# A change to a kernel

A Trainium2 kernel in raw Bass. Each change is traced through the code before it is run; then its result is given, and at the end why.

## The inputs

From the reference program:

~~~python
D_MODEL = 1024
BATCH = 1
SEQ = 128
DEPTH = 2
DEC_BATCH = 1
DEC_SEQ = 256
PAST_LEN = 128
GRID_W = 64
N_EVEN = (DEPTH + 1) // 2
N_ODD = DEPTH // 2
H_A = 4
DK_A = D_MODEL // 16
DV_A = D_MODEL // 8
GK_RANK = 16
GATE_TEMP = 16.0
H_B = 4
DK_B = D_MODEL // 16
DV_B = D_MODEL // 8
CHUNK = 64
REC_SIZES = (H_A * DK_A, H_A * DK_A, H_A * DV_A, H_A * DV_A, H_B * DK_B, H_B * DK_B, H_B * DV_B, H_B * DV_B, 2 * GK_RANK, 4 * H_B)
REC_IN = sum(REC_SIZES)
REC_OUT = H_A * DV_A + H_B * DV_B
HY_ORDER = 2
HY_EMB = 33
HY_BANDS = (HY_EMB - 1) // 2
HY_FFN = 64
HY_TARGET = 1e-2
HY_FAST_PCT = 0.3
HY_SLOW_PCT = 1.5
HY_MAX_DECAY = abs(math.log(HY_TARGET)) / HY_FAST_PCT
HY_MIN_DECAY = abs(math.log(HY_TARGET)) / HY_SLOW_PCT
N_GROUPS = 4
EXP_PER_GROUP = 4
N_EXPERTS = N_GROUPS * EXP_PER_GROUP
TOP_K = 2
D_EXPERT = D_MODEL // 2
N_MOD = 6
POS_THETA = 10000.0
EPS = 1e-6
kernel_name = 'hybrid_prefix_diffusion_gla_mlstm_hyena_hmoe'
~~~

The reference program's inputs, by name, type and shape:

~~~text
x_prompt: float32 [1, 128, 1024]
x_sample: float32 [1, 256, 1024]
state_gla: float32 [1, 1, 2, 4, 64, 128]
state_mlstm_c: float32 [1, 1, 2, 4, 64, 128]
state_mlstm_n: float32 [1, 1, 2, 4, 64]
state_mlstm_m: float32 [1, 1, 2, 4]
c: float32 [1, 1024]
c_ctx: float32 [1024]
norm1_w: float32 [2, 1024]
norm2_w: float32 [2, 1024]
norm_f_w: float32 [1024]
ada_w: float32 [2, 1024, 6144]
ada_b: float32 [2, 6144]
rec_w_in: float32 [1, 1024, 3120]
gla_gk_w: float32 [1, 2, 16, 256]
gla_gk_b: float32 [1, 2, 256]
mlstm_gate_b: float32 [1, 2, 2, 4]
gla_norm_w: float32 [1, 128]
mlstm_norm_w: float32 [1, 128]
rec_w_out: float32 [1, 1024, 1024]
hy_w_in: float32 [1, 1024, 3072]
hy_conv_w: float32 [1, 3, 3072]
hy_f_w1: float32 [1, 33, 64]
hy_f_b1: float32 [1, 64]
hy_f_freq1: float32 [1, 64]
hy_f_w2: float32 [1, 64, 64]
hy_f_b2: float32 [1, 64]
hy_f_freq2: float32 [1, 64]
hy_f_w3: float32 [1, 64, 4096]
hy_f_bias: float32 [1, 2, 1024]
hy_w_out: float32 [1, 1024, 1024]
moe_w_group: float32 [2, 1024, 4]
moe_b_group: float32 [2, 4]
moe_w_router: float32 [2, 1024, 16]
moe_b_router: float32 [2, 16]
moe_w_gate: float32 [2, 16, 1024, 512]
moe_w_up: float32 [2, 16, 1024, 512]
moe_w_down: float32 [2, 16, 512, 1024]
~~~

## The kernel

This version passes the check below. Parts that the changes do not touch are left out, as marked.

~~~python
import math
from contextlib import ExitStack
import numpy as np
import concourse.bass as bass
from concourse import mybir
F32 = mybir.dt.float32
U32 = mybir.dt.uint32
I32 = mybir.dt.int32
ALU = mybir.AluOpType
ACT = mybir.ActivationFunctionType
AX = mybir.AxisListType
P = 128
D = 1024
DC = D // P
LP, LS = 128, 256
T = LP + LS
NT = T // P
SEQS = [(0, LP), (LP, T)]
H = 4
DK, DV = 64, 128
RANK = 16
NMOD = 6
NG, EPG = 4, 4
NE = NG * EPG
CAP = 96
NTILE = CAP // 32
OVF = 3
XROWS = NE * CAP + OVF * NE * P
DE = D // 2
# ... lines 30 to 35 left out
V_ALL = V_CONV + 72
# ... lines 37 to 45 left out
    rec = np.concatenate([nf, nf, zero, nf, nb, nb, zero, nb, le, ge], axis=1).astype(np.float32)
# ... lines 47 to 53 left out
    hy = np.concatenate([cp, sp_, cp.T / LP, sp_.T / LP, ce, se, co, so_, -co, -so_,
                         ce.T / LS, se.T / LS, co.T / LS, so_.T / LS], axis=1).astype(np.float32)
    order = np.concatenate([i, LP + 2 * i, LP + 2 * i + 1])
    def linspace(a, b, n):
        return np.linspace(np.float32(a), np.float32(b), n, dtype=np.float32)
# ... lines 59 to 70 left out
    pos = []
# ... lines 72 to 74 left out
    pos = np.concatenate(pos, axis=1).astype(np.float32)
    return dict(t_common=common, t_rec=rec, t_hy=hy, t_emb=np.ascontiguousarray(emb), t_decay=dec, t_pos=pos)
def build(nc, A, O):
    ctx = ExitStack()
    with ctx:
        def sb(name, shape, dt=F32):
            return ctx.enter_context(nc.sbuf_tensor(name, shape, dt))
        semaphores = {}
        def S(name):
            if name not in semaphores:
                semaphores[name] = ctx.enter_context(nc.semaphore(name))
            return semaphores[name]
        ring = sb("ring", [P, RING, SLOT])
        xT = sb("xT", [P, DC, T])
        uT = sb("uT", [P, DC, T])
        tc_ = sb("tab_common", [P, 3 * P + NT + 4 + 2 * NE])
        ident, strict, iota = tc_[:, 0:P], tc_[:, P:2 * P], tc_[:, 2 * P:3 * P]
# ... lines 92 to 94 left out
        ones = sb("ones", [P, P])
        eps = sb("eps", [P, 1])
        vecT = sb("vecT", [P, V_ALL])
        silc = sb("silc", [P, DC, 32])
        zeros = sb("zeros", [P, 512])
        ada = sb("ada", [P, 2, NMOD * DC, 2])
        flag = sb("flag", [P, 1])[:].bitcast(I32)
# ... lines 102 to 113 stand in the diff
            def get(self, n, high=False, parts=P):
                if high:
                    a, self.high = self.high, self.high + n
                    assert self.high <= 2 * SLOT, self.high
                    return ring[0:parts, 4:6, :].rearrange("p a b -> p (a b)")[:, a:a + n]
                a, self.at = self.at, self.at + n
                assert self.at <= WORK, self.at
                return work[0:parts, a:a + n]
# ... lines 122 to 124 left out
        def claim(key, bank=None, keep=()):
            if bank is None:
                while turn[0] % 8 in keep:
                    turn[0] += 1
                bank = turn[0] % 8
                turn[0] += 1
            bank_uses[bank] += 1
            jobs[key] = (bank, bank_uses[bank], 0)
            return bank
# ... lines 134 to 143 left out
        def bank(key):
            return ps[jobs[key][0]]
        def opened(eng, key, it=0):
            b, use, per = jobs[key]
            if isinstance(it, int) and use - 1 + it * per == 0:
                return
            eng.wait_ge(bank_free[b], it * per + (use - 1))
        def full(eng, key, it=0):
            b, use, per = jobs[key]
            eng.wait_ge(bank_full[b], it * per + use)
        def done(ins, key):
            ins.then_inc(bank_full[jobs[key][0]], 1)
        def free(ins, key):
            ins.then_inc(bank_free[jobs[key][0]], 1)
        claim("vec", 7)
        ADA_BANK = 6
        def claim_ada(l, pair):
            claim(("adam", l, pair), ADA_BANK)
            claim(("adac", l, pair), ADA_BANK)
        for j in range(NT):
# ... lines 164 to 169 stand in the diff
                claim_ada(l, pair)
        held = (ADA_BANK,)
# ... lines 172 to 203 left out
        for j in range(NT):
# ... lines 205 to 228 stand in the diff
                for h in range(2):
                    body.append(((l, u, "X", h), 6 + h))
# ... lines 231 to 255 left out
        for st in range(4):
# ... lines 257 to 264 left out
            if st == 3:
                for m in range(4):
# ... lines 267 to 275 stand in the diff
                claim(("out", j, hf))
# ... lines 277 to 281 left out
        def add_load(key, slot, src, last, wait=None):
            slot_uses[slot] += 1
            loads[key] = (slot, slot_uses[slot], 0)
            order.append(("load", slot, src, last, wait))
        def ada_src(l, j):
            pair, two = j // 4, j % 4
            return A["ada_w"][l].rearrange("(k p) n -> p k n", p=P)[:, 2 * two:2 * two + 2, pair * 2048:(pair + 1) * 2048]
        def add_ada(l, j, slot):
            last = ("adam", l, j // 4) if j % 4 == 3 else ("ada_halves", 9 * l + 3 * (j // 4) + j % 4 + 1)
            add_load(("ada", l, j), slot, ada_src(l, j), last)
        def add_rec(n, slot):
            j, last = REC_ORDER[n]
            add_load(("rec", j), slot, cols(A["rec_w_in"][0], j), last)
        REC_ORDER = [(0, ("qka", 3)), (3, ("qkb", 3)), (1, ("va", 2)), (4, ("vb", 2)), (2, ("ra", 2)), (5, ("ob", 2))]
# ... lines 296 to 337 left out
        adar = work[:, 18800:18800 + 512]
# ... lines 339 to 344 left out
        a.at = 0
        B_ = a.get(4 * T).rearrange("p (m t) -> p m t", m=4)
# ... lines 347 to 387 left out
        msq = a.get(DC * T).rearrange("p (k t) -> p k t", k=DC)
        a.at = 0
        stage = a.get(2 * NT * D)
        utok = a.get(NT * D).rearrange("p (j d) -> p j d", j=NT)
        ug = a.get(2 * D).rearrange("p (u d) -> p u d", u=2)
        a.at = 18436
        lg = a.get(NT * 20).rearrange("p (j c) -> p j c", j=NT)
        R4 = [a.get(NT * 4).rearrange("p (j c) -> p j c", j=NT) for _ in range(12)]
        R1 = [a.get(NT) for _ in range(10)]
        R5 = [a.get(NT * 5).rearrange("p (j c) -> p j c", j=NT) for _ in range(2)]
# ... lines 398 to 404 stand in the diff
        hh = b.get(2 * P).rearrange("p (u n) -> p u n", u=2)
# ... lines 406 to 444 left out
        def mod(l, part, m, v):
            return ada[:, l, part * DC + m, v:v + 1]
        def bc(ap, shape):
            return ap.to_broadcast(shape)
        def x_ready(eng, name, m):
            if name in ("moe0", "moe1"):
                evacuated(eng, ("ro" if name == "moe0" else "ho", m))
            else:
                for j in range(NT):
# ... lines 454 to 463 stand in the diff
            ins.then_inc(S("u_chunks"), 1)
        def evacuated(eng, key, it=0):
            b, use, per = jobs[key]
            eng.wait_ge(bank_free[b], it * per + use)
        REC_SMALL = 2 + 6 + 3 + 12
        squares = {"rec": sq, "moe0": msq, "hy": hsq, "moe1": msq, "fin": hsq}
        MODV = {"rec": (0, 0), "moe0": (0, 3), "hy": (1, 0), "moe1": (1, 3)}
        NVEC = {"rec": V_N1, "moe0": V_N2, "hy": V_N1 + DC, "moe1": V_N2 + DC, "fin": V_NF}
        block = ctx.enter_context(nc.Block())
        @block.sync
        def _(sp):
            slot_last = [None] * RING
            last_expert = NE // 2 - 1
            def load(item):
                _, slot, src, last, _ = item
# ... lines 479 to 484 left out
                if src.shape[0] == P:
                    dst = ring[:, slot, :].rearrange("p (k n) -> p k n", k=src.shape[1])
                else:
                    dst = ring[0:src.shape[0], slot, :]
# ... lines 489 to 579 left out
        def _(pool):
# ... lines 581 to 639 left out
            for d in range(2):
# ... lines 641 to 644 left out
                at = (LP - 1, 0)[d]
                pool.wait_ge(S("m_rows"), 1)
                pool.dma_start(O[5][0, 0, d].rearrange("(h o) -> h o", o=1), g36[32 * d:32 * d + 4, 2, at:at + 1]).then_inc(S("states_stored"), 16)
# ... lines 648 to 655 left out
            ):
                pool.dma_start(dst, src).then_inc(S("hy_small_loaded"), 16)
            pool.dma_start(thy, A["t_hy"]).then_inc(S("dft_loaded"), 16)
            pool.dma_start(dcy, A["t_decay"].rearrange("(j p) n -> p j n", p=P)).then_inc(S("decay_loaded"), 16)
            pool.memset(h2T[64:65, :], 0.0).then_inc(S("h2_row"), 1)
# ... lines 661 to 670 stand in the diff
                for j in range(NT):
                    for q in range(2):
# ... lines 673 to 679 stand in the diff
                    pool.dma_start(ug[0:CAP, u, :], x_dram[e * CAP:(e + 1) * CAP, :]).then_inc(S(f"rows{u}_loaded"), 16)
                def token_rows(written):
                    for u in range(2):
                        pool.wait_ge(S(f"y{u}_stored"), 4 * 16 * (NE // 2) * (l + 1))
                    for j in range(NT):
                        for q in range(2):
                            pool.indirect_dma_start(cmb[:, q, j, :], None, written,
                                                    bass.IndirectOffsetOnAxis(ap=ridx[:, j, q:q + 1], axis=0)).then_inc(S(f"token_rows_{j}"), 16)
                pool.wait_ge(S("overflow_flag"), l + 1)
                over = pool.value_load(flag[0:1, 0:1], min_val=0, max_val=T)
                with pool.If(over > CAP):
                    for n in range(2 * NE * OVF):
                        pool.dma_start(x_dram[NE * CAP + 64 * n:NE * CAP + 64 * n + 64, :].rearrange("p (h n) -> p h n", h=2),
                                       bc(zeros[0:64].unsqueeze(1), [64, 2, 512])).then_inc(S(f"over{l}_cleared"), 16)
                    pool.wait_ge(S(f"over{l}_cleared"), 16 * 2 * NE * OVF)
                    for j in range(NT):
                        for q in range(2):
                            pool.indirect_dma_start(x_dram, bass.IndirectOffsetOnAxis(ap=ridx[:, j, q:q + 1], axis=0),
                                                    utok[:, j, :], None).then_inc(S(f"over{l}_scattered"), 16)
                    pool.wait_ge(S(f"over{l}_scattered"), 16 * 2 * NT)
                    pool.nop().then_inc(S(f"over{l}_x_ready"), 1)
                    pool.wait_ge(S(f"over{l}_y_stored"), 16 * NE * OVF + 16)
                    token_rows(y_dram)
# ... lines 703 to 708 stand in the diff
                pool.tensor_tensor(Pr[:, :, 0, :], Pr[:, :, 0, :], Pi[:, :, 1, :], ALU.subtract).then_inc(S("y_re"), 1)
# ... lines 710 to 712 left out
                for q in (4, 5):
# ... lines 714 to 719 stand in the diff
            nchain = [0]
            def chain(ins):
                nchain[0] += 1
                ins.then_inc(S("act_chain"), 1)
                act.wait_ge(S("act_chain"), nchain[0])
# ... lines 725 to 734 left out
            ):
                act.dma_start(dst, src).then_inc(S("vec_rows_loaded"), 16)
# ... lines 737 to 740 left out
            def ada_rows(l, pair):
# ... lines 742 to 748 stand in the diff
            def square_part(name, m):
                x_ready(act, name, m)
                act.activation(squares[name][:, m, :], xT[:, m, :], ACT.Square).then_inc(S("squares"), 1)
# ... lines 752 to 754 left out
            def root(name):
                full(act, ("ss", name))
                act.wait_ge(S("eps_set"), 1)
                free(act.activation(rstd[:], bank(("ss", name))[:, 0:T], ACT.Sqrt, bias=eps[:, 0:1], scale=1.0 / D), ("ss", name))
            def modulate(name):
                root(name)
                for m in range(DC):
                    add_shift(act, name, m)
# ... lines 763 to 833 left out
            for j in range(NT):
# ... lines 835 to 845 left out
                act.wait_ge(S("sums"), j + 1)
                act.activation(rms[:, 1, j, :], rms[:, 0, j, :], ACT.Sqrt, bias=eps[:, 0:1], scale=1.0 / DV).then_inc(S("head_rms"), 1)
# ... lines 848 to 851 left out
            def sine(n):
                act.wait_ge(S("sin_in"), n + 1)
                act.activation((h1T, h2T[0:64])[n], srt[:, 0, :], ACT.Sin).then_inc(S("sin_out"), 1)
            def spectrum(st):
                for q in range(6):
                    full(act, ("K", st, q))
                    free(act.copy(Kf[st % 2][:, q, :], bank(("K", st, q))[:]), ("K", st, q))
            def moe(l):
# ... lines 860 to 875 stand in the diff
                    full(act, (l, u, "X", 0), it)
                    free(act.copy(xg[:, u, 0:4, :], bank((l, u, "X", 0))[:, 0:4 * CAP].rearrange("p (k s) -> p k s", k=4)), (l, u, "X", 0))
# ... lines 878 to 885 left out
                def body(it, first, last):
                    for u in range(2):
                        for i in range(NTILE):
# ... lines 889 to 891 left out
                                rows_out(b_it, b_u, b_i)
# ... lines 893 to 899 stand in the diff
                    body(it, False, False)
# ... lines 901 to 904 left out
                with act.If(over > CAP):
                    for c in range(OVF):
                        with act.Fori(0, NE) as e:
                            n = e + NE * c
                            act.wait_ge(S(f"over{l}_x"), n + 1)
                            act.copy(xov[:, 0:4, :], ps[0][:].rearrange("p (k s) -> p k s", k=4)).then_inc(S(f"over{l}_xcopy"), 1)
# ... lines 911 to 913 left out
                            act.copy(yov[:, 0:512], ps[5][:]).then_inc(S(f"over{l}_ya"), 1)
# ... lines 915 to 946 left out
        def _(v):
            nchain = [0]
            def chain(ins):
                nchain[0] += 1
                ins.then_inc(S("dve_chain"), 1)
                v.wait_ge(S("dve_chain"), nchain[0])
# ... lines 953 to 958 left out
            v.tensor_tensor(x_in[:, 1:3, :], x_in[:, 1:3, :], pos_in, ALU.add).then_inc(S("x_pos"), 1)
# ... lines 960 to 962 left out
            def ada_cols(l, pair):
                key = ("adac", l, pair)
                at = V_ADA + l * NMOD * DC + 2 * DC * pair
                full(v, key)
                rows = bank(key)[:].rearrange("p (m q r) -> p m q r", m=4, q=4)[:, :, :, 0:2]
                bias = vecT[:, at:at + 2 * DC].rearrange("p (q m) -> p m q", m=4).unsqueeze(3)
                out = ada[:, l, 2 * DC * pair:2 * DC * (pair + 1), :].rearrange("p (q m) v -> p m q v", m=4)
                free(v.tensor_tensor(out, rows, bc(bias, [P, 4, 4, 2]), ALU.add), key)
            def modulate(name):
                s = squares[name]
                if name != "fin":
# ... lines 974 to 980 stand in the diff
                    v.wait_ge(S("mA_ready"), MODS.index(name) + 1)
                evacuated(v, ("ss", name))
                chain(v.reciprocal(rstd[:], rstd[:]))
                for m in range(DC):
                    if name == "fin":
                        v.scalar_tensor_tensor(uT[:, m, :], xT[:, m, :], col(V_NF + m), rstd[:],
                                               ALU.mult, ALU.mult).then_inc(S("fin_u"), 1)
                        continue
                    for q, (a0, a1) in enumerate(SEQS):
                        ins = v.scalar_tensor_tensor(s[:, m, a0:a1], xT[:, m, a0:a1], mA[:, m, q:q + 1], rstd[:, a0:a1],
                                                     ALU.mult, ALU.mult)
                    ins.then_inc(S("xn"), 1)
# ... lines 993 to 1163 left out
                v.tensor_reduce(rms[:, 0, j, 4:8], osq[:, j, :].rearrange("p (h n) -> p h n", h=H), AX.X, ALU.add).then_inc(S("sums"), 1)
# ... lines 1165 to 1173 left out
            def sin_argument(n, key):
# ... lines 1175 to 1180 left out
                chain(v.tensor_scalar(srt[:, 1, :], srt[:, 0, :], 1.0 / (2 * math.pi), MAGIC, ALU.mult, ALU.add))
                chain(v.tensor_scalar(srt[:, 1, :], srt[:, 1, :], MAGIC, None, ALU.subtract))
# ... lines 1183 to 1194 stand in the diff
                minus, plus = ((2 * od + d) * D + c * 512 for d in range(2))
# ... lines 1196 to 1200 left out
                v.scalar_tensor_tensor(pl_, pl_, 2.0, mn, ALU.mult, ALU.add).then_inc(S("filter_weights"), 1)
# ... lines 1202 to 1211 left out
            def first_of(out, vals, tmp, top):
                chain(v.tensor_reduce(top, vals, AX.X, ALU.max))
                chain(v.tensor_tensor(tmp, vals, bc(top.unsqueeze(2), [P, NT, 4]), ALU.is_equal))
                chain(v.tensor_tensor(tmp, tmp, bc(w4.unsqueeze(1), [P, NT, 4]), ALU.mult))
# ... lines 1216 to 1231 stand in the diff
                chain(v.tensor_tensor(R5[0][:, :, 0:4], gl, bc(gmax.unsqueeze(2), [P, NT, 4]), ALU.subtract))
                el = lg[:, :, NG:].rearrange("p j (g e) -> p j g e", g=NG)
# ... lines 1234 to 1239 left out
                v.tensor_tensor(R5[0][:, :, 4:5], m2.unsqueeze(2), m1.unsqueeze(2), ALU.subtract).then_inc(S("exp_in"), 1)
                g4 = goh.unsqueeze(3)
                for oh, dst in ((oh1, o1), (oh2, o2)):
# ... lines 1243 to 1251 stand in the diff
                for c in range(1, OVF):
                    chain(v.tensor_scalar(t16, pl, float(CAP + c * P), float(NE * P - P), ALU.is_ge, ALU.mult))
                    chain(v.tensor_tensor(rows, rows, t16, ALU.add))
# ... lines 1255 to 1262 stand in the diff
                evacuated(v, ("cnt", l))
                v.nop().then_inc(S("overflow_flag"), 1)
# ... lines 1265 to 1273 left out
                    free(v.tensor_copy(xg[:, u, 4:8, :], bank((l, u, "X", 1))[:, 0:4 * CAP].rearrange("p (k s) -> p k s", k=4)), (l, u, "X", 1))
# ... lines 1275 to 1282 left out
                def body(it, first, last):
                    for u in range(2):
                        for i in range(NTILE):
                            if u + i or not first:
                                b_it, b_u, b_i = (it, u, i - 1) if i else (it, 0, NTILE - 1) if u else (it - 1, 1, NTILE - 1)
                                hidden_t(b_it, b_u, b_i)
# ... lines 1289 to 1295 stand in the diff
                body(0, True, False)
# ... lines 1297 to 1360 left out
            for st, (c, od) in enumerate(STAGES):
# ... lines 1362 to 1379 left out
                v.tensor_tensor(Fs[:, 0, :, :], Pr[:, 0, :, :], Pr[:, 1, :, :], ALU.add).then_inc(S("z_even"), 1)
                if st < 2:
                    filters(st + 2)
                for q in ((1, 2, 0) if od == 0 else range(4)):
# ... lines 1384 to 1388 left out
                    else:
                        m = 4 * c + q
# ... lines 1391 to 1396 stand in the diff
            modulate("fin")
# ... lines 1398 to 1401 left out
        def _(pe):
            def transposes(key, blocks):
                opened(pe, key)
                for at, src in blocks:
                    p, n = src.shape
                    ins = pe.transpose(bank(key)[0:n, at:at + p], src, ident[0:p, 0:p])
                done(ins, key)
            def accumulate(key, out, pairs):
                n = len(pairs)
                for i, (lhsT, rhs) in enumerate(pairs):
                    ins = pe.matmul(out, lhsT, rhs, start=(i == 0), stop=(i == n - 1))
                return ins
# ... lines 1414 to 1437 left out
            def sumsq_part(name, m):
                key = ("ss", name)
                if m == 0:
                    opened(pe, key)
                    pe.wait_ge(S("ones_set"), 1)
                pe.wait_ge(S("squares"), MODS.index(name) * DC + m + 1)
                ins = pe.matmul(bank(key)[:, 0:T], ones[:], squares[name][:, m, :], start=(m == 0), stop=(m == DC - 1))
                if m == DC - 1:
                    done(ins, key)
# ... lines 1447 to 1452 stand in the diff
            def wide(key, w, rows=P, fresh=None):
                opened(pe, key)
                for k in range(DC):
                    if fresh is not None:
                        u_ready(pe, fresh, k)
                    ins = pe.matmul(bank(key)[0:rows, 0:T], w(k), uT[:, k, :], start=(k == 0), stop=(k == DC - 1))
                done(ins, key)
# ... lines 1460 to 1595 left out
            for j in range(NT):
                for d in range(2):
                    for hp in range(2):
                        key = ("num", j, d, hp)
                        opened(pe, key)
                        for hh_ in range(2):
# ... lines 1602 to 1605 left out
                            pairs = [(Wm[:, 4 * d + h, o0:o0 + P], vb[:, s, h, :]) for s, o0 in PB[(d, j)]]
                            if j:
# ... lines 1608 to 1613 stand in the diff
                    transposes(("mixT", j, hf), [(n * P, mix_tok[:, j, (4 * hf + n) * P:(4 * hf + n + 1) * P]) for n in range(4)])
            for j in range(NT):
                for hf in range(2):
                    evacuated(pe, ("mixT", j, hf))
            for jb in range(2):
                w = loaded(pe, ("ro", jb)).rearrange("p (k n) -> p k n", k=DC)
                for mm in range(4):
# ... lines 1621 to 1636 stand in the diff
                c, od = STAGES[st]
                key, at = ("hb", st), (2 * od + 1) * D + c * 512
                opened(pe, key)
                done(pe.matmul(bank(key)[64:65, :], h2T[0:64, 0:1], w3[0:64, at:at + 512], start=True, stop=True), key)
            def filters(st):
                c, od = STAGES[st]
                pe.wait_ge(S("h2_row"), 3)
                pe.wait_ge(S("filter_weights"), st + 1)
                for j in range(NT):
                    for kind in range(2):
                        key = ("filt", st, j, kind)
                        opened(pe, key)
                        at = (2 * od + 1 - kind) * D + c * 512
                        done(pe.matmul(bank(key)[:], h2T[:, j * P:(j + 1) * P], w3[0:65, at:at + 512], start=True, stop=True), key)
            def spectrum(st):
# ... lines 1652 to 1655 left out
                for q, terms in enumerate((((CE, e, 0), (CO, o, 0)), ((SE, e, 1), (SO, o, 1)), ((CE, e, 0), (NCO, o, 0)), ((SE, e, 1), (NSO, o, 1)),
                                           ((CP, p, 0),), ((SP, p, 1),))):
                    key = ("K", st, q)
# ... lines 1659 to 1675 stand in the diff
                key = ("pos", l)
                opened(pe, key)
# ... lines 1678 to 1684 left out
                base = moe_base[l]
# ... lines 1686 to 1692 stand in the diff
                        ins = pe.transpose(bank(key)[:, n * CAP:(n + 1) * CAP], ug[0:CAP, u, k * P:(k + 1) * P], ident[0:CAP, 0:CAP])
                    done(ins, key)
                def gate_up(it, u, i, half):
                    key = (l, u, "GU", i)
                    if half == 0:
                        if i == 0:
                            for h in range(2):
                                evacuated(pe, (l, u, "X", h), it)
                            for kind in range(2):
                                n = 3 * u + kind
                                pe.wait_ge(S(f"slot{n}_loaded"), 16 * base[n] + 16 + it * 16)
                        opened(pe, key, it)
                    for k in range(4 * half, 4 * half + 4):
                        for q in range(4):
                            at = k * DE + q * P
# ... lines 1708 to 1717 left out
                def down(it, u, i):
                    key = (l, u, "Y", i)
                    n = 3 * u + 2
                    if i == 0:
                        pe.wait_ge(S(f"slot{n}_loaded"), 16 * base[n] + 16 + it * 16)
                    evacuated(pe, (l, u, "HT", i), it)
                    opened(pe, key, it)
                    for k in range(4):
                        for q in range(4):
                            at = k * D + q * 256
# ... lines 1728 to 1730 left out
                def body(it, first, last):
                    for u in range(2):
                        for i in range(NTILE):
                            gate_up(it, u, i, 0)
                            if u + i or not first:
                                b_it, b_u, b_i = (it, u, i - 1) if i else (it, 0, NTILE - 1) if u else (it - 1, 1, NTILE - 1)
                                hidden_t(b_it, b_u, b_i)
# ... lines 1738 to 1751 stand in the diff
                body(NE // 2 - 1, False, True)
# ... lines 1753 to 1866 left out
            for jb in range(2):
                loaded(pe, ("ho", jb))
                for mm in range(4):
                    m = 4 * jb + mm
                    if jb:
# ... lines 1872 to 1879 stand in the diff
            for j in range(NT):
# ... lines 1881 to 1883 left out
def kernel(**inputs):
# ... lines 1885 to 1887 left out
    arrays, A = {}, {}
# ... lines 1889 to 1891 left out
        A[name] = nc.dram_tensor(f"in_{name}", a.shape, mybir.dt.from_np(a.dtype), kind="ExternalInput").ap()
    O = [nc.dram_tensor(f"out_{i}", shape, F32, kind="ExternalOutput").ap() for i, shape in enumerate(_OUTS)]
# ... lines 1894 to 1896 left out
~~~

## The check

Each version is built for the chip and then run in the instruction-level simulator with its race detector on. The run must end, and the outputs must be finite and agree with the reference within bounds. A version can fail by a data race, a semaphore race, a deadlock, NaN or inf, wrong values, a read of memory that it has not written, or a refusal by the build. The simulator fills memory that was never written with NaN and refuses most reads of bytes that still belong to an earlier tile.

## Change 1, to the kernel above

~~~diff
--- before.py
+++ after.py
@@ -102,12 +102,14 @@
         mA = sb("mA", [P, DC, 2])
         rstd = sb("rstd", [P, T])
         b20 = sb("b20", [P, 2, NG + NE])
+        route_c = sb("route_c", [P, 2, NT, NG + NE])
         wr = sb("wr", [P, DC, 2, NG + NE])
         WORK = 19716
         work = sb("work", [P, WORK])
         ps = [ctx.enter_context(nc.psum_tensor(f"ps{b}", [P, 512], F32)) for b in range(8)]
         x_dram = nc.dram_tensor("x_rows", [XROWS, D], F32).ap()
         y_dram = nc.dram_tensor("y_rows", [XROWS, D], F32).ap()
+        shift_dram = nc.dram_tensor("shift_rows", [2, 2, D], F32).ap()
         class Arena:
             def __init__(self):
                 self.at, self.high = 0, 0
@@ -164,6 +166,7 @@
             for hf in range(2):
                 claim(("x", j, hf), (2 * j + hf) % 5)
         MODS = ["rec", "moe0", "hy", "moe1", "fin"]
+        UMODS = ["rec", "hy"]
         claim(("ss", "rec"), 5)
         for l in range(2):
             for pair in range(3):
@@ -205,24 +208,24 @@
             for d in range(2):
                 for hp in range(2):
                     claim(("num", j, d, hp))
+        claim("shw", 7)
         for j in range(NT):
             for hf in range(2):
-                claim(("mixT", j, hf))
-        claim(("ss", "moe0"), 7)
+                claim(("mixT", j, hf), 2 * j + hf)
+        claim(("rt", 0), 7)
+        claim(("rs", 0), 6)
         for m in range(DC):
-            claim(("ro", m), m % 7)
-            if m == 3:
+            claim(("ro", m), m % 6)
+            if m == 2:
                 claim("f1", 5)
-            if m == 6:
+            if m == 5:
                 claim("f2", 1)
         def claim_moe(l):
-            claim(("routeT", l), 0)
+            claim(("rtt", l), 1)
             for j in range(NT):
                 for hf in range(2):
-                    claim(("ut", l, j, hf), (1, 2, 3, 4, 1, 0)[2 * j + hf])
-                if j == 1:
-                    claim(("route", l), 7)
-            claim(("pos", l), 3)
+                    claim(("xt", l, j, hf), (2, 3, 4, 5, 6, 0)[2 * j + hf])
+            claim(("pos", l), 7)
             claim(("cnt", l), 1)
             body = []
             for u in range(2):
@@ -267,9 +270,10 @@
                     claim(("ho", m), m)
             for q in range(NT if st < 2 else 4):
                 claim(("inv", st, q), None if st < 3 else 4 + q)
-        claim(("ss", "moe1"), 7)
+        claim(("rt", 1), 7)
+        claim(("rs", 1), 6)
         for m in range(4, DC):
-            claim(("ho", m), m % 7)
+            claim(("ho", m), m % 6)
         claim_moe(1)
         for j in range(NT):
             for hf in range(2):
@@ -398,7 +402,14 @@
         R16 = [a.get(NT * 16).rearrange("p (j c) -> p j c", j=NT) for _ in range(8)]
         ridx = a.get(NT * 2).bitcast(U32).rearrange("p (j c) -> p j c", j=NT)
         cmax = a.get(2)
-        logitT = a.get(T, parts=NG + NE)
+        rts = a.get(2 * P, parts=96)
+        oh0 = a.get(NT * CAP).rearrange("p (j s) -> p j s", j=NT)
+        a.at = 3840
+        diag = a.get(2 * D).rearrange("p (v m n) -> p v m n", v=2, m=DC)
+        a.at = 9216
+        shift_bc = a.get(2 * D).rearrange("p (v d) -> p v d", v=2)
+        wrm = a.get(2 * DC * 32).rearrange("p (v k c) -> p v k c", v=2, k=DC)
+        shift_in = work[:, 2 * NT * D:3 * NT * D].rearrange("p (v d) -> p v d", v=3)
         b = Arena()
         xg = b.get(2 * DC * CAP).rearrange("p (u k s) -> p u k s", u=2, k=DC)
         sg = b.get(2 * P).rearrange("p (u n) -> p u n", u=2)
@@ -454,10 +465,10 @@
                     key = ("x", j) if name == "rec" else ("yT", 0 if name == "hy" else 1, j)
                     evacuated(eng, key + (m // 4,))
         def u_ready(eng, name, m):
-            eng.wait_ge(S("u_chunks"), MODS.index(name) * DC + m + 1)
+            eng.wait_ge(S("u_chunks"), UMODS.index(name) * DC + m + 1)
         def add_shift(eng, name, m):
             l, part = MODV[name]
-            eng.wait_ge(S("xn"), MODS.index(name) * DC + m + 1)
+            eng.wait_ge(S("xn"), UMODS.index(name) * DC + m + 1)
             for q, (a0, a1) in enumerate(SEQS):
                 out, src, b_ = uT[:, m, a0:a1], squares[name][:, m, a0:a1], mod(l, part, m, q)
                 ins = eng.activation(out, src, ACT.Identity, bias=b_)
@@ -661,10 +672,24 @@
             pool.wait_ge(S("h2_row"), 1)
             for a0, _ in SEQS:
                 pool.memset(h2T[64:65, a0:a0 + 1], 1.0).then_inc(S("h2_row"), 1)
+            def shift_rows(l):
+                pool.wait_ge(S("shift_stored"), 32 * (l + 1))
+                pool.wait_ge(S("h2_row"), 3)
+                pool.dma_start(shift_in[:, 0:2, :].rearrange("p v d -> p (v d)"),
+                               shift_dram[l].rearrange("v d -> (v d)").partition_broadcast(P)).then_inc(S("shift_loaded"), 16)
+                pool.dma_start(shift_in[:, 2, :], A["ada_b"][l, 3 * D:4 * D].partition_broadcast(P)).then_inc(S("shift_loaded"), 16)
+                pool.wait_ge(S("shift_loaded"), 32 * (l + 1))
+                for v in range(2):
+                    pool.tensor_tensor(shift_bc[:, v, :].rearrange("p (k m r) -> p m r k", k=DC, m=DC),
+                                       shift_in[:, v, :].rearrange("p (m r k) -> p m r k", m=DC, k=DC),
+                                       shift_in[:, 2, :].rearrange("p (m r k) -> p m r k", m=DC, k=DC), ALU.add).then_inc(S("shift_ready"), 1)
             def moe(l):
-                for j in range(NT):
+                pool.wait_ge(S("shift_ready"), 2 * (l + 1))
+                for j in range(2):
                     for hf in range(2):
-                        evacuated(pool, ("ut", l, j, hf))
+                        evacuated(pool, ("xt", l, j, hf))
+                    pool.tensor_tensor(utok[:, j, :], utok[:, j, :], shift_bc[:, j, :], ALU.add).then_inc(S("u_rows"), 1)
+                pool.wait_ge(S("u_rows"), NT * (l + 1))
                 pool.wait_ge(S("rows_known"), l + 1)
                 if l == 0:
                     pool.wait_ge(S("x_rows_cleared"), 16)
@@ -673,7 +698,7 @@
                         pool.indirect_dma_start(x_dram, bass.IndirectOffsetOnAxis(ap=ridx[:, j, q:q + 1], axis=0),
                                                 utok[:, j, :], None).then_inc(S("x_rows_stored"), 16)
                 pool.wait_ge(S("x_rows_stored"), 16 * 2 * NT * (l + 1))
-                for e in range(NE):
+                for e in range(1, NE):
                     it, u = e // 2, e % 2
                     if e >= 2:
                         full(pool, (l, u, "X", 1), it - 1)
@@ -703,6 +728,7 @@
                 with pool.Else():
                     token_rows(y_dram[0:NE * CAP, :])
                 pool.nop()
+            shift_rows(0)
             moe(0)
             for st in range(4):
                 pool.wait_ge(S("cross"), st + 1)
@@ -714,6 +740,9 @@
                     evacuated(pool, ("F", st, q))
                 pool.tensor_tensor(Yp[:, 0, :], Yp[:, 0, :], Yq[:, 1, :], ALU.subtract).then_inc(S("y_prompt"), 1)
                 pool.tensor_tensor(Yp[:, 1, :], Yp[:, 1, :], Yq[:, 0, :], ALU.add).then_inc(S("y_prompt"), 1)
+            for q in range(4):
+                evacuated(pool, ("inv", 3, q))
+            shift_rows(1)
             moe(1)
         @block.scalar
         def _(act):
@@ -742,7 +771,13 @@
                 full(act, ("adam", l, pair))
                 if l or pair:
                     full(act, ("adac", l - (pair == 0), (pair - 1) % 3))
+                if pair == 2 or l and pair == 0:
+                    act.wait_ge(S("shift_stored"), 32 * (l + (pair == 2)))
                 free(act.copy(adar, bank(("adam", l, pair))[:]), ("adam", l, pair))
+                if pair == 1:
+                    evacuated(act, ("adam", l, pair))
+                    for hf in range(2):
+                        act.dma_start(shift_dram[l, :, hf * 512:(hf + 1) * 512], adar[64 + 32 * hf:66 + 32 * hf, :]).then_inc(S("shift_stored"), 16)
             for j in range(NT):
                 full(act, ("x", j, 0))
                 free(act.copy(xT[:, 0:4, j * P:(j + 1) * P], bank(("x", j, 0))[:].rearrange("p (n t) -> p n t", n=4)), ("x", j, 0))
@@ -860,16 +895,22 @@
                 if l == 0:
                     for m in range(DC):
                         square_part("moe0", m)
-                        if m in (4, 7):
-                            sine((m - 4) // 3)
+                        if m in (3, 6):
+                            sine(m // 3 - 1)
                 else:
                     square("moe1")
-                modulate(f"moe{l}")
+                full(act, ("rtt", l))
+                act.wait_ge(S("eps_set"), 1)
+                act.activation(R1[8], bank(("rtt", l))[:, 96:192].rearrange("p (j c) -> p j c", j=NT)[:, :, 0], ACT.Sqrt,
+                               bias=eps[:, 0:1], scale=1.0 / D).then_inc(S("token_rms"), 1)
+                act.wait_ge(S("token_rstd"), l + 1)
                 for j in range(NT):
                     for hf in range(2):
-                        full(act, ("ut", l, j, hf))
+                        key = ("xt", l, j, hf)
+                        full(act, key)
                         dst = utok[:, j, :].rearrange("p (k m r) -> p m r k", k=DC, m=DC)[:, 4 * hf:4 * hf + 4]
-                        free(act.copy(dst, bank(("ut", l, j, hf))[:].rearrange("p (m r k) -> p m r k", m=4, k=DC)), ("ut", l, j, hf))
+                        free(act.activation(dst, bank(key)[:].rearrange("p (m r k) -> p m r k", m=4, k=DC), ACT.Copy,
+                                            scale=R1[6][:, j:j + 1]), key)
                 act.wait_ge(S("exp_in"), l + 1)
                 act.activation(R5[1], R5[0], ACT.Exp).then_inc(S("exp_out"), 1)
                 def rows_in(it, u):
@@ -893,7 +934,7 @@
                             else:
                                 rows_in(0, 0)
                                 silu(it, u, i)
-                            if i == 0 and not (last and u):
+                            if i == (2 if first and not u else 0) and not (last and u):
                                 rows_in(it + u, 1 - u)
                 body(0, True, False)
                 with act.Fori(1, NE // 2 - 1) as it:
@@ -974,7 +1015,7 @@
                     l, part = MODV[name]
                     evacuated(v, ("adac", l, (part + 1) // 2))
                     if name != "rec":
-                        v.wait_ge(S("xn"), MODS.index(name) * DC)
+                        v.wait_ge(S("xn"), UMODS.index(name) * DC)
                     v.scalar_tensor_tensor(mA[:], ada[:, l, (part + 1) * DC:(part + 2) * DC, :], 1.0,
                                            bc(vecT[:, NVEC[name]:NVEC[name] + DC].unsqueeze(2), [P, DC, 2]),
                                            ALU.add, ALU.mult).then_inc(S("mA_ready"), 1)
@@ -1183,12 +1224,32 @@
                 chain(v.scalar_tensor_tensor(srt[:, 0, :], srt[:, 1, :], -TWO_PI_HI, srt[:, 0, :], ALU.mult, ALU.add))
                 chain(v.scalar_tensor_tensor(srt[:, 0, :], srt[:, 1, :], -(2 * math.pi - TWO_PI_HI), srt[:, 0, :], ALU.mult, ALU.add))
                 v.tensor_scalar(srt[:, 0, :], srt[:, 0, :], 3.1415925, -3.1415925, ALU.min, ALU.max).then_inc(S("sin_in"), 1)
-            evacuated(v, ("adac", 0, 1))
+            def route_weights(l):
+                evacuated(v, ("adac", l, 2))
+                v.wait_ge(S("xn"), (l + 1) * DC)
+                chain(v.scalar_tensor_tensor(mA[:], ada[:, l, 4 * DC:5 * DC, :], 1.0,
+                                             bc(vecT[:, NVEC[f"moe{l}"]:NVEC[f"moe{l}"] + DC].unsqueeze(2), [P, DC, 2]),
+                                             ALU.add, ALU.mult))
+                chain(v.memset(wrm, 0.0))
+                for q in range(2):
+                    v.tensor_tensor(wrm[:, q, :, 0:NG + NE], wr[:, :, l, :], bc(mA[:, :, q:q + 1], [P, DC, NG + NE]), ALU.mult)
+                for q in range(2):
+                    ins = v.tensor_tensor(diag[:, q, :, :], bc(ident.unsqueeze(1), [P, DC, P]), bc(mA[:, :, q:q + 1], [P, DC, P]), ALU.mult)
+                ins.then_inc(S("route_weights"), 1)
+            full(v, ("mixT", NT - 1, 1))
+            full(v, "shw")
+            v.wait_ge(S("router_loaded"), 16 * 8)
+            for l in range(2):
+                for j in range(NT):
+                    at = (2 * l + min(j, 1)) * 20
+                    ins = v.tensor_tensor(route_c[:, l, j, :], bank("shw")[:, at:at + 20], b20[:, l, :], ALU.add)
+            free(ins, "shw")
+            route_weights(0)
             for m in range(DC):
                 residual(("ro", m), m, 0, 2)
-                if m == 3:
+                if m == 2:
                     sin_argument(0, "f1")
-                if m == 6:
+                if m == 5:
                     sin_argument(1, "f2")
             def filter_weights(st):
                 c, od = STAGES[st]
@@ -1216,16 +1277,18 @@
                 chain(v.tensor_reduce(R1[9], tmp, AX.X, ALU.max))
                 chain(v.tensor_tensor(out, tmp, bc(R1[9].unsqueeze(2), [P, NT, 4]), ALU.is_equal))
             def moe(l):
-                modulate(f"moe{l}")
-                full(v, ("routeT", l))
-                free(v.tensor_copy(logitT, bank(("routeT", l))[0:NG + NE, 0:T]), ("routeT", l))
-                full(v, ("route", l))
-                v.wait_ge(S("router_loaded"), 16 * 8)
-                free(v.tensor_tensor(lg, bank(("route", l))[:, 0:60].rearrange("p (j c) -> p j c", j=NT),
-                                     bc(b20[:, l, :].unsqueeze(1), [P, NT, 20]), ALU.add), ("route", l))
-                evacuated(v, ("route", l))
+                for n, key in enumerate((("rt", l), ("rs", l))):
+                    full(v, key)
+                    free(v.tensor_copy(rts[:, n * P:(n + 1) * P], bank(key)[0:96, 0:P]), key)
+                v.wait_ge(S("token_rms"), l + 1)
+                v.reciprocal(R1[6], R1[8]).then_inc(S("token_rstd"), 1)
+                v.wait_ge(S("token_rstd"), l + 1)
+                logits = bank(("rtt", l))[:, 0:96].rearrange("p (j c) -> p j c", j=NT)[:, :, 0:NG + NE]
+                free(v.tensor_tensor(lg, logits, bc(R1[6].unsqueeze(2), [P, NT, NG + NE]), ALU.mult), ("rtt", l))
+                evacuated(v, ("rtt", l))
+                chain(v.tensor_tensor(lg, lg, route_c[:, l, :, :], ALU.add))
                 goh, tmp, ein, oh1, oh2, e2, gin, gmsk, t4 = R4[:9]
-                gmax, m1, m2, esum, pg, w1, w2 = R1[:7]
+                gmax, m1, m2, esum, w1, w2 = R1[:6]
                 pl, mask, o1, o2, t16, rows = R16[:6]
                 gl = lg[:, :, 0:NG]
                 first_of(goh, gl, tmp, gmax)
@@ -1243,9 +1306,17 @@
                     chain(v.tensor_tensor(dst.rearrange("p j (g e) -> p j g e", g=NG), bc(g4, [P, NT, NG, EPG]),
                                           bc(oh.unsqueeze(2), [P, NT, NG, EPG]), ALU.mult))
                 v.tensor_tensor(mask, o1, o2, ALU.add).then_inc(S("mask"), 1)
+                for hf in range(2):
+                    evacuated(v, ("xt", l, NT - 1, hf))
+                v.wait_ge(S("shift_ready"), 2 * (l + 1))
+                v.tensor_tensor(utok[:, NT - 1, :], utok[:, NT - 1, :], shift_bc[:, 1, :], ALU.add).then_inc(S("u_rows"), 1)
                 full(v, ("pos", l))
                 free(v.tensor_copy(pl, bank(("pos", l))[:, 0:48].rearrange("p (j e) -> p j e", j=NT)), ("pos", l))
                 evacuated(v, ("pos", l))
+                v.wait_ge(S("mask"), l + 1)
+                for j in range(NT):
+                    ins = v.tensor_scalar(oh0[:, j, :], iota[:, 0:CAP], pl[:, j, 0:1], mask[:, j, 0:1], ALU.is_equal, ALU.mult)
+                ins.then_inc(S("first_slots"), 1)
                 chain(v.tensor_tensor(rows, pl, bc(ebase.unsqueeze(1), [P, NT, NE]), ALU.add))
                 chain(v.scalar_tensor_tensor(t16, pl, float(CAP), bc(ostep.unsqueeze(1), [P, NT, NE]), ALU.is_ge, ALU.mult))
                 chain(v.tensor_tensor(rows, rows, t16, ALU.add))
@@ -1255,8 +1326,10 @@
                 for q, oh in ((0, o1), (1, o2)):
                     chain(v.tensor_tensor(t16, rows, oh, ALU.mult))
                     chain(v.tensor_reduce(R1[7 + q], t16, AX.X, ALU.add))
-                    chain(v.tensor_copy(ridx[:, :, q:q + 1], R1[7 + q].unsqueeze(2)))
-                v.nop().then_inc(S("rows_known"), 1)
+                    ins = v.tensor_copy(ridx[:, :, q:q + 1], R1[7 + q].unsqueeze(2))
+                    if q == 0:
+                        chain(ins)
+                ins.then_inc(S("rows_known"), 1)
                 full(v, ("cnt", l))
                 chain(v.tensor_reduce(cmax[:, 0:1], bank(("cnt", l))[:, 0:NE], AX.X, ALU.max))
                 free(v.tensor_copy(flag, cmax[:, 0:1]), ("cnt", l))
@@ -1289,7 +1362,7 @@
                             else:
                                 rows_in(0, 0)
                             hidden(it, u, i)
-                            if i == 1 and not (last and u):
+                            if i == (2 if first and not u else 1) and not (last and u):
                                 rows_in(it + u, 1 - u)
                             if i == 1 and last and u and l == 0:
                                 filter_weights(0)
@@ -1391,6 +1464,7 @@
                         v.tensor_tensor(uT[:, m, 0:P], x2T[:, m, 0:P], bank(key)[:, 0:P], ALU.mult)
                         free(v.tensor_tensor(uT[:, m, P:T].rearrange("p (t h) -> p h t", h=2), x2T[:, m, P:T].rearrange("p (t h) -> p h t", h=2),
                                              bank(key)[:, P:T].rearrange("p (h t) -> p h t", h=2), ALU.mult), key)
+            route_weights(1)
             for m in range(DC):
                 residual(("ho", m), m, 1, 2)
             moe(1)
@@ -1447,6 +1521,25 @@
             def sumsq(name):
                 for m in range(DC):
                     sumsq_part(name, m)
+            def route_part(l, m):
+                key, sums = ("rt", l), ("rs", l)
+                if m == 0:
+                    opened(pe, key)
+                    opened(pe, sums)
+                    pe.wait_ge(S("ones_set"), 1)
+                    pe.wait_ge(S("route_weights"), l + 1)
+                evacuated(pe, (("ro", "ho")[l], m))
+                for j in range(NT):
+                    ins = pe.matmul(bank(key)[32 * j:32 * j + 32, 0:P], wrm[:, min(j, 1), m, :], xT[:, m, j * P:(j + 1) * P],
+                                    start=(m == 0), stop=(m == DC - 1))
+                if m == DC - 1:
+                    done(ins, key)
+                pe.wait_ge(S("squares"), (1 + 2 * l) * DC + m + 1)
+                for j in range(NT):
+                    ins = pe.matmul(bank(sums)[32 * j:32 * j + 32, 0:P], ones[:, 0:32], msq[:, m, j * P:(j + 1) * P],
+                                    start=(m == 0), stop=(m == DC - 1))
+                if m == DC - 1:
+                    done(ins, sums)
             def all_u(name):
                 for m in range(DC):
                     u_ready(pe, name, m)
@@ -1608,6 +1701,15 @@
                                 pairs.append((qin[r0:r0 + DK, d, kc, (j - 1) * P:j * P], C0[r0:r0 + DK, d, kc, :]))
                             ins = accumulate(key, bank(key)[:, hh_ * 129:(hh_ + 1) * 129], pairs)
                         done(ins, key)
+            pe.wait_ge(S("router_loaded"), 16 * 8)
+            opened(pe, "shw")
+            for l in range(2):
+                for q in range(2):
+                    at = (2 * l + q) * 20
+                    evacuated(pe, ("adac", l, 1))
+                    ins = accumulate("shw", bank("shw")[:, at:at + 20],
+                                     [(bc(mod(l, 3, k, q), [P, P]), wr[:, k, l, :]) for k in range(DC)])
+            done(ins, "shw")
             for j in range(NT):
                 pe.wait_ge(S("mix"), j + 1)
                 for hf in range(2):
@@ -1621,16 +1723,16 @@
                     m = 4 * jb + mm
                     wide(("ro", m), lambda k: w[:, k, mm * P:(mm + 1) * P])
                     if m:
-                        sumsq_part("moe0", m - 1)
-                    if m == 3:
+                        route_part(0, m - 1)
+                    if m == 2:
                         pe.wait_ge(S("hy_small_loaded"), 16 * 7)
                         opened(pe, "f1")
                         done(pe.matmul(bank("f1")[0:64, 0:T], hw1, embT, start=True, stop=True), "f1")
-                    if m == 6:
+                    if m == 5:
                         pe.wait_ge(S("sin_out"), 1)
                         opened(pe, "f2")
                         done(pe.matmul(bank("f2")[0:64, 0:T], hw2, h1T, start=True, stop=True), "f2")
-            sumsq_part("moe0", DC - 1)
+            route_part(0, DC - 1)
             CP, SP, GRP, GIP, CE, SE, CO, SO, NCO, NSO, GRE, GIE, GRO, GIO = (thy[:, n * P:(n + 1) * P] for n in range(14))
             w3 = ring[:, 0, :]
             def first_taps(st):
@@ -1659,17 +1761,20 @@
                     opened(pe, key)
                     done(accumulate(key, bank(key)[:], [(tab, h[:, kind, :]) for tab, h, kind in terms]), key)
             def moe(l):
-                pe.wait_ge(S("router_loaded"), 16 * 8)
-                wide(("routeT", l), lambda k: wr[:, k, l, :], NG + NE, fresh=f"moe{l}")
+                key = ("rtt", l)
+                opened(pe, key)
+                for n in range(2):
+                    evacuated(pe, (("rt", "rs")[n], l))
+                    ins = pe.transpose(bank(key)[:, n * 96:(n + 1) * 96], rts[:, n * P:(n + 1) * P], ident[0:96, 0:96])
+                done(ins, key)
                 for j in range(NT):
                     for hf in range(2):
-                        transposes(("ut", l, j, hf), [(n * P, uT[:, 4 * hf + n, j * P:(j + 1) * P]) for n in range(4)])
-                    if j == 1:
-                        key = ("route", l)
+                        key = ("xt", l, j, hf)
                         opened(pe, key)
-                        evacuated(pe, ("routeT", l))
-                        for q in range(NT):
-                            ins = pe.transpose(bank(key)[:, 20 * q:20 * q + 20], logitT[:, q * P:(q + 1) * P], ident[0:20, 0:20])
+                        for n in range(4):
+                            m = 4 * hf + n
+                            ins = pe.matmul(bank(key)[:, n * P:(n + 1) * P], xT[:, m, j * P:(j + 1) * P], diag[:, min(j, 1), m, :],
+                                            start=True, stop=True)
                         done(ins, key)
                 mask = R16[1]
                 pe.wait_ge(S("mask"), l + 1)
@@ -1686,7 +1791,7 @@
                 def rows_t(it, u, h):
                     key = (l, u, "X", h)
                     if h == 0:
-                        pe.wait_ge(S(f"rows{u}_loaded"), (it + l * (NE // 2)) * 16 + 16)
+                        pe.wait_ge(S(f"rows{u}_loaded"), (it + l * (NE // 2 - 1 + u)) * 16 + 16 * u)
                     opened(pe, key, it)
                     for n in range(4):
                         k = 4 * h + n
@@ -1738,14 +1843,26 @@
                             gate_up(it, u, i, 1)
                             if u + i or not first:
                                 down(b_it, b_u, b_i)
-                            if i < 2 and not (last and u):
+                            if first and u == 0:
+                                if i == 2:
+                                    rows_t(it, 1, 0)
+                                    rows_t(it, 1, 1)
+                            elif i < 2 and not (last and u):
                                 rows_t(it + u, 1 - u, i)
                             if i == 0 and last and u and l == 0:
                                 loaded(pe, "w3")
                                 pe.wait_ge(S("sin_out"), 2)
                                 first_taps(0)
-                rows_t(0, 0, 0)
-                rows_t(0, 0, 1)
+                pe.wait_ge(S("u_rows"), NT * (l + 1))
+                pe.wait_ge(S("first_slots"), l + 1)
+                for h in range(2):
+                    key = (l, 0, "X", h)
+                    opened(pe, key)
+                    for n in range(4):
+                        k = 4 * h + n
+                        ins = accumulate(key, bank(key)[:, n * CAP:(n + 1) * CAP],
+                                         [(utok[:, j, k * P:(k + 1) * P], oh0[:, j, :]) for j in range(NT)])
+                    done(ins, key)
                 body(0, True, False)
                 with pe.Fori(1, NE // 2 - 1) as it:
                     body(it, False, False)
@@ -1872,8 +1989,8 @@
                         opened(pe, ("ho", m))
                     project_out(m, range(4 if jb == 0 else 0, DC))
                     if m:
-                        sumsq_part("moe1", m - 1)
-            sumsq_part("moe1", DC - 1)
+                        route_part(1, m - 1)
+            route_part(1, DC - 1)
             moe(1)
             sumsq("fin")
             pe.wait_ge(S("fin_u"), DC)
~~~

### Trace

1. Hunks in order.
 - Buffers: `route_c` and `shift_dram` are new.
 - Claims: `UMODS = ["rec", "hy"]`; `shw` on bank 7; mixT on banks 0-5; `rt` 7, `rs` 6; ro and ho modulo 6; f1 and f2 one step earlier; `rtt` 1, `xt` 2,3,4,5,6,0, `pos` 7.
 - Work map: `rts`, `oh0`, `diag`, `shift_bc`, `wrm`, `shift_in`.
 - Waits on `u_chunks` and `xn` now index UMODS.
 - Pool: `shift_rows`, adds into `utok`, expert loads from e=1.
 - Act: stores of `adar` rows, sine timing, token rms, scaled copies to `utok`.
 - Vector: `route_weights`, `route_c`, new routing, `oh0`; `modulate` for the MoE stages is gone.
 - PE: `route_part`, `shw`, transposes of `rts`, `xt` matmuls, X for expert 0 from one-hots.

2. Work space. From 18436: lg 60, R4 144, R1 30, R5 30 reach 18700. R16 is 384 to 19084, ridx 6, cmax 2, rts 256 to 19348, oh0 288 to 19636. WORK is 19716, so it fits. For total SBUF, `route_c` adds 2·3·20·4 = 480 bytes a partition; a total cannot be formed because lines are left out.

3. Bank order. Bank 5 goes mixT(2,1), f1, ro5, and PE opens f1 after ro2 and before ro5. Bank 1 goes ro1, f2, ro7, rtt, cnt; PE opens f2 after ro5 and rtt after ro7. Bank 7 goes shw, rt, pos, then X half 1. Bank 6 goes rs, xt(2,0), X half 0. The claims match the PE order.

4. Can f1 and f2 lock up? PE makes f1 after ro2; Vector runs `sin_argument(0, "f1")` after residual 2; Act runs `sine(0)` after square 3. PE makes ro3 to ro5 meanwhile, its `route_part(0, 3)` needing only square 3. At m=5 `pe.wait_ge(S("sin_out"), 1)` is met. m=6 gives `sine(6//3-1)` = `sine(1)`. No cycle here.

5. Shift store. Pair 1 holds columns 2048..4095; part 3 is 3072..4095, quadrants 2 and 3, and `adar[64 + 32 * hf:66 + 32 * hf, :]` takes those rows. Two stores add 32. Pair 2 waits 32·(l+1), and l=1 pair 0 waits 32, before `adar` is overwritten. Act waits `evacuated` before the stores. Pool waits 32·(l+1) before reading the DRAM rows. These values agree.

6. `shift_bc` spans 9216..11264, the bytes of `ug`. The first row load, e=1, comes after `pool.wait_ge(S("u_rows"), NT * (l + 1))`: two Pool adds and one Vector add, 3 then 6. That line orders the reuse.

7. `shift_in` is `work[:, 6144:9216]`. stage is 6144 wide, so `utok` is those same bytes. Act writes `utok` after `act.wait_ge(S("token_rstd"), l + 1)`. Does anything put Pool's reads of `shift_in` before that write? `shift_ready` is awaited only by Pool in `moe` and by Vector just before its own add, after the xt copies. The waits printed for Act (`rtt`, `eps_set`, `token_rstd`, `xt`) come from PE and Vector work that does not depend on `shift_ready`. No printed line closes this. Under ordinary timing Pool has all eight ro projections in which to finish, so whether it is caught depends on earlier left-out ordering and on how the detector orders accesses. It remains a possible fault of kind B.

8. Route matmuls. `wrm[:, min(j, 1), m, :]` is [128,32] and output partitions are 32j..32j+31, separate quadrants. The Trainium skill on PSUM says `first_mm` clears bits per bank and written quadrant, so the three open groups do not erase one another. Transposing [96,128] gives 96 columns; the sum for j is at column 32j of the second half, as Act reads.

9. X for e=0. lhsT is `utok[:, j, k*128..]`, rhs `oh0[:, j, :]`, [128,96], over j=0..2, into four disjoint 96-column groups finished one after another. PE waits `u_rows` and `first_slots`. For loads, u=0 gets seven a layer and u=1 eight: `(it + l * (NE // 2 - 1 + u)) * 16 + 16 * u` gives 16 for (it=1,u=0,l=0), 16 for (0,1,0), 128 for (1,0,1) and 144 for (0,1,1). All are reachable in order. In the first body, Act, Vector and PE all move the u=1 rows to i=2.

10. The modulate removals. Who counted on them? `u_chunks` and `xn` now run rec 8, hy 16, and the waits use UMODS: `route_weights(0)` waits xn 8 and `route_weights(1)` waits 16, both reached in turn.

11. `mA_ready` remains. It is incremented by the line ending `ALU.add, ALU.mult).then_inc(S("mA_ready"), 1)` in Vector's `modulate`. Directly after it stands the untouched line `v.wait_ge(S("mA_ready"), MODS.index(name) + 1)`. Before the change, rec, moe0, hy and moe1 each incremented, so waits 1, 2, 3, 4 matched.

12. After the change, Vector's `moe(l)` no longer calls `modulate(f"moe{l}")`. `route_weights` writes `mA` under `chain(...)`, which increments `dve_chain`, not `mA_ready`. MODS is still `["rec", "moe0", "hy", "moe1", "fin"]`.
 - rec: increment to 1, wait for 1, passes.
 - hy: `v.wait_ge(S("xn"), UMODS.index(name) * DC)` is 8 and passes; increment to 2; the wait asks for `MODS.index("hy") + 1` = 3.
 - The only later printed call is `modulate("fin")`, which skips this block and lies behind the wait on the same queue.

13. Could another engine supply the third increment? No other printed line increments `mA_ready`, and the passing counts 1..4 are fully explained by the four modulate calls. Vector therefore stops in `modulate("hy")`. The xn chunks of hy are never written, Act's `add_shift` waits for xn 9, and PE waits for u_chunks 9.

14. Weighing. The hang of steps 11-13 is certain on every schedule: a count of 2 against a wait for 3. The `shift_in`/`utok` overlap is met earlier, in MoE 0, but is only a possible race. The forecast is a deadlock in the hy modulation, with a data race as the lesser alternative.

Verdict before the run: it deadlocks (chance of passing: 3 in 100).

### Result

The version failed with a data race.

~~~text
RaceCondition: Single-core race (core 0)
WRITE(work) without proper synchronization with prior op READ(work) which is Pool instruction #83, but this WRITE is only synchronized with Pool instructions through #58.
Prior Instruction I-710 :  PL TensorTensor wait:S[shift_loaded]>=32 out=[dt.float32@work_set+9216:[[19716, 128], [1, 128], [128, 8]]] in=[dt.float32@work_set+6144:[[19716, 128], [1, 1024]], dt.float32@work_set+8192:[[19716, 128], [1, 1024]]] op=AluOpType.add  update:S[shift_ready]++1
Current Instruction I-1517 : ACT Activation wait:S[bank2_full]>=14 out=[dt.float32@work_set+6144:[[19716, 128], [1, 64], [128, 8]]] in=[dt.float32@ps2_set:[[512, 128], [1, 512]], 0, dt.float32@work_set+18658:[[19716, 128], [1, 1]], 0] func=ActivationFunctionType.Copy  update:S[bank2_free]++1
~~~

## Trying a fix

Step 7: ACT I-1517 overwrites `work` from 6144, `shift_in` as `utok`, without waiting for Pool's read I-710, #83, being ordered only through #58. Act needs `shift_ready` before its copies. Steps 11-13 name a second fault, the `mA_ready` count, still indexed by MODS; it needs UMODS.

~~~diff
--- before.py
+++ after.py
@@ -905,4 +905,5 @@
                                bias=eps[:, 0:1], scale=1.0 / D).then_inc(S("token_rms"), 1)
                 act.wait_ge(S("token_rstd"), l + 1)
+                act.wait_ge(S("shift_ready"), 2 * (l + 1))
                 for j in range(NT):
                     for hf in range(2):
@@ -1020,5 +1021,5 @@
                                            bc(vecT[:, NVEC[name]:NVEC[name] + DC].unsqueeze(2), [P, DC, 2]),
                                            ALU.add, ALU.mult).then_inc(S("mA_ready"), 1)
-                    v.wait_ge(S("mA_ready"), MODS.index(name) + 1)
+                    v.wait_ge(S("mA_ready"), UMODS.index(name) + 1)
                 evacuated(v, ("ss", name))
                 chain(v.reciprocal(rstd[:], rstd[:]))
~~~

Act now waits for 2, then 4, `shift_ready` increments, so both Pool adds of the layer have read `shift_in` before `utok` is written. Pool's `shift_rows` needs nothing that Act does after this wait, so no cycle appears. The `mA_ready` waits become 1 and 2, matching rec and hy. The remaining risk is layer 1, where `shift_in`, `diag` and `wrm` reuse Hyena's work bytes and left-out lines may still touch them. Chance of passing: 77 in 100.

The patched version passed the check.

The run confirms both hunks together, not either alone, and the patched version was not run on a chip. The new Act wait cures the race. It gives up the overlap of the `j = 0` copy with Pool's second add: there `2 * l + 1` would do. Vector could instead wait before incrementing `token_rstd`. The forecast's "so no cycle appears" rested on left-out lines, among them Pool's lines before each `shift_rows`; the run bears it out.

## Why change 1 failed

The Trainium skill's overview says engines synchronise only through semaphores and calls unsynchronised access to the same memory a real hazard. The kernel before the change had no `shift_in`, so Pool had no such read of these bytes. On a chip nothing printed orders the read and the write either. If Pool is late it adds token data in place of shifts; how often that would happen is not run.

The trace in hindsight. Step 7 found the pair and then weakened it: "Under ordinary timing Pool has all eight ro projections in which to finish". That timing was assumed. A missing order is what the check reports, however far apart the accesses fall. Step 7 also let the answer depend on "earlier left-out ordering". `shift_ready` is new in the diff, so no left-out line waits for it, and Pool's next increment after the adds, on `u_rows`, comes only after Act's `j = 0` copies, the reported write among them. Step 14 then ranked it below the hang as "only a possible race", although it also placed it earlier, in MoE 0. The printed waits on `shift_ready`, none of them on Act, were enough to forecast the data race.

Steps 11 to 13 hold by the code: the count reaches 2 and `MODS.index("hy") + 1` asks for 3. No run showed that hang, since the race ended the first run and the patched version already has `UMODS.index(name) + 1`.

Step 10 says of the `xn` waits "both reached in turn", which step 13 contradicts for 16: in the failing version the hy chunks are never written.

To carry over. When a change lays a new staging buffer over bytes that another engine writes later, look for a wait, or a chain of waits, that leads from the last reader's completion to that write. If no wait orders the pair, forecast the race, without discounting it by expected timing, ahead of a hang that comes later in the program.
